# A change to a kernel

A Trainium2 kernel in raw Bass for eight cores. Each change is traced through the code before it is run; then its result is given, and at the end why.

## The inputs

From the reference program:

~~~python
D_MODEL = 1024
BATCH = 16
SEQ = 2048
DEPTH = 2
CHUNK = 64
Q_BLOCK = 128
N_MIXERS = 2
N_RET_LAYERS = (DEPTH + 1) // 2
N_MLA_LAYERS = DEPTH // 2
RMS_EPS = 1e-6
ROPE_THETA = 10000.0
RET_HEADS = D_MODEL // 256
RET_QK_DIM = 256
RET_V_DIM = 2 * D_MODEL // RET_HEADS
RET_GAMMA_BASE = -5.0
MLA_HEADS = D_MODEL // 128
MLA_Q_RANK = 384
MLA_KV_RANK = D_MODEL // 4
MLA_NOPE_DIM = 128
MLA_ROPE_DIM = 64
MLA_V_DIM = 128
MLA_QK_DIM = MLA_NOPE_DIM + MLA_ROPE_DIM
MASK_VALUE = -1e30
FFN_DIM = 2816
CONV_WIDTH = 3
kernel_name = "hybrid_retention_mla_convffn_trunk"
def setup_inputs(seed: int = 0) -> dict:
    key = jax.random.key(seed)
    ks = jax.random.split(key, 20)
    def dense(k, lead, fan_in, fan_out):
        return jax.random.normal(k, (lead, fan_in, fan_out), jnp.float32) * (fan_in ** -0.5)
    def gain(k, shape):
        return 1.0 + 0.01 * jax.random.normal(k, shape, jnp.float32)
    R, M, L = N_RET_LAYERS, N_MLA_LAYERS, DEPTH
    ret_in_width = 2 * RET_HEADS * RET_QK_DIM + 2 * RET_HEADS * RET_V_DIM
    mla_in_width = MLA_Q_RANK + MLA_KV_RANK + MLA_ROPE_DIM
    return {
        "x": jax.random.normal(ks[0], (BATCH, SEQ, D_MODEL), jnp.float32),
        "ret_norm": gain(ks[1], (R, D_MODEL)),
        "ret_w_in": dense(ks[2], R, D_MODEL, ret_in_width),
        "ret_gn": gain(ks[3], (R, RET_HEADS, RET_V_DIM)),
        "ret_w_out": dense(ks[4], R, RET_HEADS * RET_V_DIM, D_MODEL),
        "mla_norm": gain(ks[5], (M, D_MODEL)),
        "mla_w_in": dense(ks[6], M, D_MODEL, mla_in_width),
        "mla_q_norm": gain(ks[7], (M, MLA_Q_RANK)),
        "mla_w_qb": dense(ks[8], M, MLA_Q_RANK, MLA_HEADS * MLA_QK_DIM),
        "mla_kv_norm": gain(ks[9], (M, MLA_KV_RANK)),
        "mla_w_kvb": dense(ks[10], M, MLA_KV_RANK, MLA_HEADS * (MLA_NOPE_DIM + MLA_V_DIM)),
        "mla_q_head_norm": gain(ks[11], (M, MLA_QK_DIM)),
        "mla_k_head_norm": gain(ks[12], (M, MLA_QK_DIM)),
        "mla_w_out": dense(ks[13], M, MLA_HEADS * MLA_V_DIM, D_MODEL),
        "ffn_norm": gain(ks[14], (L, D_MODEL)),
        "ffn_w_in": dense(ks[15], L, D_MODEL, 2 * FFN_DIM),
        "ffn_conv_w": jax.random.normal(ks[16], (L, CONV_WIDTH, FFN_DIM), jnp.float32) * (CONV_WIDTH ** -0.5),
        "ffn_conv_b": 0.01 * jax.random.normal(ks[17], (L, FFN_DIM), jnp.float32),
        "ffn_w_out": dense(ks[18], L, FFN_DIM, D_MODEL),
    }
~~~

## The kernel

This version passes the check below. Parts that the changes do not touch are left out, as marked.

~~~python
import numpy as np
from contextlib import ExitStack, contextmanager
import concourse.bass as bass
import concourse.mybir as mybir
from concourse.bass_utils import run_bass_kernel_spmd
F32 = mybir.dt.float32
BF16 = mybir.dt.bfloat16
AF = mybir.ActivationFunctionType
ALU = mybir.AluOpType
D = 1024
S = 2048
NC8 = 8
EPS = 1e-6
THETA = 10000.0
FFN = 2816
NF = FFN // 128
# ... lines 17 to 24 left out
class WPack:
    def __init__(self):
        self.parts = []
        self.index = {}
        self.off = 0
    def add(self, name, arr3):
        a = np.ascontiguousarray(arr3, dtype=np.float32)
        assert a.shape[0] == 128
        n = int(np.prod(a.shape[1:]))
        assert n <= SLOT, (name, a.shape)
        self.index[name] = (self.off, tuple(a.shape[1:]))
        self.parts.append(a.reshape(-1))
        self.off += 128 * n
# ... lines 38 to 40 left out
    def add(name, kc, cols):
        nonlocal off
        idx[name] = (off, (kc, cols))
        off += 128 * kc * cols
# ... lines 45 to 61 left out
def pack_weights(inp):
# ... lines 63 to 73 left out
    for l in range(2):
# ... lines 75 to 78 left out
        for d in range(8):
            wp.add('f%do%d_0' % (l, d), _kt(wo[0:1408, d * 128:(d + 1) * 128]))
            wp.add('f%do%d_1' % (l, d), _kt(wo[1408:2816, d * 128:(d + 1) * 128]))
    mwi = inp['mla_w_in'][0]
    wp.add('mi0', _kt(mwi[:, 0:256])); wp.add('mi1', _kt(mwi[:, 256:512]))
    wp.add('mi2', _kt(np.concatenate([mwi[:, 512:704], np.zeros((1024, 64), np.float32)], axis=1)))
    wqb = inp['mla_w_qb'][0]
    for h in range(8):
        wp.add('mq%d' % h, _kt(np.concatenate([wqb[:, h * 192:(h + 1) * 192], np.zeros((384, 64), np.float32)], axis=1)))
    wkvb = inp['mla_w_kvb'][0].reshape(256, 8, 256)
    wp.add('mkn', _kt(np.ascontiguousarray(wkvb[:, :, 0:128]).reshape(256, 1024)))
    wp.add('mv', _kt(np.ascontiguousarray(wkvb[:, :, 128:256]).reshape(256, 1024)))
    mwo = inp['mla_w_out'][0]
    for h in range(8):
        wp.add('mo%d' % h, _kt(mwo[h * 128:(h + 1) * 128, :]))
    idx, tot = weight_index()
    assert tot == wp.off
    for k in idx:
        assert idx[k] == wp.index[k], k
# ... lines 98 to 104 stand in the diff
    p[:, P_RETGN:P_RETGN + 16] = _col(inp['ret_gn'][0].reshape(-1))
    p[:, P_MLAN:P_MLAN + 8] = _col(inp['mla_norm'][0])
    p[:, P_QN:P_QN + 3] = _col(inp['mla_q_norm'][0])
    p[:, P_KVN:P_KVN + 2] = _col(inp['mla_kv_norm'][0])
    p[:, P_QHN] = inp['mla_q_head_norm'][0][0:128]
    p[0:64, P_QHR] = inp['mla_q_head_norm'][0][128:192]
    p[:, P_KHN] = inp['mla_k_head_norm'][0][0:128]
    p[0:64, P_KHR] = inp['mla_k_head_norm'][0][128:192]
    for l in range(2):
        p[:, P_FFNN + 8 * l:P_FFNN + 8 * l + 8] = _col(inp['ffn_norm'][l])
# ... lines 115 to 141 stand in the diff
        misc[32 + i, 128 + i] = -1.0
# ... lines 143 to 153 stand in the diff
        self.eng = {'pe': nc.tensor, 'act': nc.scalar, 'dve': nc.vector, 'pool': nc.gpsimd, 'sp': nc.sync}
        self.semh = {}
        for e in self.eng:
            self.semh[e] = es.enter_context(nc.semaphore('sem_' + e))
        self.cnt = {e: 0 for e in self.eng}
        self.pend = {e: False for e in self.eng}
# ... lines 160 to 166 stand in the diff
                return
            k, v = tok
            if deps.get(k, 0) < v:
# ... lines 170 to 180 stand in the diff
        for k, v in deps.items():
            if k == e and e == 'pe':
                continue
            if seen.get(k, 0) >= v:
                continue
            if k in self.cnt:
                assert v <= self.cnt[k], ('future dependency', e, k, v, self.cnt[k])
            eng.wait_ge(self.semh[k], v)
            seen[k] = v
    def op(self, e, fn, reads=(), writes=(), signal=True):
        self._waits(e, reads, writes)
        ins = fn(self.eng[e])
        self.nops += 1
        if signal:
            self.cnt[e] += 1
            ins.then_inc(self.semh[e], 1)
            tok = (e, self.cnt[e]); self.pend[e] = False
        else:
            tok = (e, self.cnt[e] + 1); self.pend[e] = True
        for b in reads:
            b.r[e] = tok
        for b in writes:
            b.w = tok; b.r = {}
        return ins
    def dma(self, e, out, in_, reads=(), writes=(), **kw):
        tgt = writes[0]
        if tgt.dsem is None:
# ... lines 208 to 214 stand in the diff
        tok = (tgt.dsem, tgt.dcnt)
        for b in reads:
            b.r[tgt.dsem] = tok
        for b in writes:
# ... lines 219 to 227 stand in the diff
    def __init__(self):
        self.q = []; self.t = 0; self.n = 0
    def add(self, delay, fn, tag=0):
        self.n += 1
        self.q.append((self.t + delay, self.n, tag, fn))
    def tick(self):
        self.t += 1
        due = sorted([x for x in self.q if x[0] <= self.t], key=lambda x: (x[0], x[1]))
        self.q = [x for x in self.q if x[0] > self.t]
        for x in due:
            x[3]()
    def flush(self, maxtag=None):
        while True:
            sel = sorted([x for x in self.q if maxtag is None or x[2] <= maxtag], key=lambda x: (x[0], x[1]))
            if not sel:
                return
            self.q = [x for x in self.q if not (maxtag is None or x[2] <= maxtag)]
            for x in sel:
                x[3]()
class Rot:
    def __init__(self, items):
        self.items = list(items); self.i = 0
    def __call__(self):
        x = self.items[self.i % len(self.items)]; self.i += 1
        return x
def build_program(nseq=2, layers=('ret', 'ffn0', 'mla', 'ffn1')):
    nc = bass.Bass("TRN2", target_bir_lowering=False)
    widx, wtot = weight_index()
# ... lines 256 to 264 stand in the diff
        kb = KB(nc, es)
        uid = [0]
        def sb(name, shape, dt, stack=es):
            uid[0] += 1
            return stack.enter_context(nc.sbuf_tensor("%s_%d" % (name, uid[0]), shape, dt))
        xT = sb("xT", [128, 8, S], F32)
        xb = [Buf('x%d' % i) for i in range(4)]
        ob = [Buf('o%d' % i) for i in range(4)]
        ring = sb("ring", [128, RING, SLOT], BF16)
        ringb = [Buf('ring%d' % i) for i in range(RING)]
        prm = sb("prm_s", [128, NPRM], F32); prmb = Buf('prm')
        identb = sb("identb", [128, 128], BF16)
# ... lines 277 to 283 stand in the diff
        ring_i = [0]
        def wtile(name):
            off, (kc, cols) = widx[name]
            n = kc * cols
            slot = ring_i[0] % RING; ring_i[0] += 1
            src = wts[off:off + 128 * n].rearrange("(p n) -> p n", p=128)
            kb.dma('pool', ring[:, slot, 0:n], src, writes=[ringb[slot]], max_dma_last_dim=8192)
            return ring[:, slot, 0:n].rearrange("p (k c) -> p k c", k=kc), ringb[slot]
        @contextmanager
        def scope():
            with ExitStack() as st:
                yield st
                kb.barrier()
        def MM(out, lhsT, rhs, start, stop, reads, writes, signal=True):
            return kb.op('pe', lambda e: e.matmul(out, lhsT, rhs, start=start, stop=stop), reads, writes, signal)
        def ACT(out, in_, func, reads, writes, **kw):
            return kb.op('act', lambda e: e.activation(out=out, in_=in_, func=func, **kw), reads, writes)
        def TT(out, a, b, op, reads, writes):
            return kb.op('dve', lambda e: e.tensor_tensor(out=out, in0=a, in1=b, op=op), reads, writes)
# ... lines 303 to 320 stand in the diff
            for c in range(8):
                ACT(sqt[:, c % 2, :], xT[:, c, t0:t0 + 512], AF.Square, [xb[tile_i]], [sqtb[c % 2]])
                MM(ps, ones[:], sqt[:, c % 2, :], c == 0, c == 7, [sqtb[c % 2], constb], [psb])
            rms_rstd(ps, psb, D)
            for c in range(8):
                STT(hT[:, c, hcol0:hcol0 + 512], xT[:, c, t0:t0 + 512], prm[:, gain_col + c:gain_col + c + 1],
                    rstd[:], ALU.mult, ALU.mult, [xb[tile_i], prmb, rstdb], [hbuf])
        def ffn_layer(l, after_T0=None):
            with scope() as st:
                hT = sb("f_hT", [128, 8, S], BF16, st); hb = [[Buf('f_h%d_%d' % (i, c)) for c in range(8)] for i in range(4)]
                uT = sb("f_uT", [128, NF, 1024], BF16, st); ub = [Buf('f_u%d' % f) for f in range(NF)]
                halo = sb("f_halo", [128, 2, NF, 2], F32, st); halob = [[Buf('f_halo%d_%d' % (a, f)) for f in range(NF)] for a in range(2)]
                cbuf = sb("f_c", [128, 2, 512], F32, st); cb = [Buf('f_c0'), Buf('f_c1')]
                sbuf = sb("f_s", [128, 2, 512], F32, st); sbb = [Buf('f_s0'), Buf('f_s1')]
                sq8 = sb("f_sq8", [128, 8, 512], BF16, st); sq8b = Buf('f_sq8')
                rota = Rot([0, 1, 2]); rotg = Rot([3, 4, 5]); roty = Rot([6, 7])
                step = 0
                cw = lambda k, f: prm[:, P_CW + (l * 3 + k) * NF + f:P_CW + (l * 3 + k) * NF + f + 1]
                cbias = lambda f: prm[:, P_CB + l * NF + f:P_CB + l * NF + f + 1]
                gcol = P_FFNN + 8 * l
# ... lines 341 to 343 left out
                def norm_b(ti):
                    ps, psb = bank(6 + ti % 2)
# ... lines 346 to 357 left out
                for T in range(2):
                    for f in range(NF):
# ... lines 360 to 371 left out
                        for tt in range(2):
# ... lines 373 to 388 left out
                            if not (T == 0 and tt == 0):
                                STT(cc[:, 0:1], halo[:, 1 - hp, f, 1:2], cw(1, f), cc[:, 0:1], ALU.mult, ALU.add, [halob[1 - hp][f], prmb, cb[k]], [cb[k]])
                                STT(cc[:, 0:2], halo[:, 1 - hp, f, 0:2], cw(0, f), cc[:, 0:2], ALU.mult, ALU.add, [halob[1 - hp][f], prmb, cb[k]], [cb[k]])
                            ACT(sbuf[:, k, :], cc, AF.Silu, [cb[k]], [sbb[k]])
                            TT(uT[:, f, us], sbuf[:, k, :], pa, ALU.mult, [sbb[k], pab], [ub[f]])
                    for d in range(8):
                        wa, wab = wtile('f%do%d_0' % (l, d)); wb_, wbb = wtile('f%do%d_1' % (l, d))
                        for tt in range(2):
                            py, pyb = bank(roty())
                            us = slice(tt * 512, (tt + 1) * 512)
                            ts = slice(T * 1024 + tt * 512, T * 1024 + (tt + 1) * 512)
                            for kk in range(NF):
                                w, wbf = (wa, wab) if kk < 11 else (wb_, wbb)
                                MM(py, w[:, kk % 11, :], uT[:, kk, us], kk == 0, kk == NF - 1, [wbf, ub[kk]], [pyb],
                                   signal=(kk == NF - 1))
                            xi = xb[T * 2 + tt]
                            TT(xT[:, d, ts], xT[:, d, ts], py, ALU.add, [xi, pyb], [xi])
                    if T == 0 and after_T0 is not None:
                        after_T0()
# ... lines 408 to 548 stand in the diff
                ckvn = sb("m_ckvn", [128, 2, S], BF16, so); ckb = [Buf('m_ck%d' % i) for i in range(4)]
                KrT = sb("m_kr", [128, S], BF16, so); krb = [Buf('m_kr%d' % i) for i in range(4)]
                sqkr = sb("m_sqkr", [128, S], BF16, so); sqkrb = [Buf('m_sqkr%d' % i) for i in range(4)]
                mrope = sb("m_rope", [128, 2, S], F32, so); mropeb = Buf('m_rope')
# ... lines 553 to 558 stand in the diff
                    pr, prb = bank(pbank)
                    MM(pr, rotb[:], src_ap, True, True, [constb, src_buf], [prb])
                    return pr, prb
                def rope64_ew(src_ap, src_buf, pr, prb, dst_ap, dst_buf, ts):
                    TT(t12[:, 0, :], src_ap, mrope[:, 0, ts], ALU.mult, [src_buf, mropeb], [tb_[0]])
                    TT(t12[:, 1, :], pr, mrope[:, 1, ts], ALU.mult, [prb, mropeb], [tb_[1]])
                    TT(dst_ap, t12[:, 0, :], t12[:, 1, :], ALU.add, [tb_[0], tb_[1]], [dst_buf])
                with scope() as s1:
                    hT = sb("m_hT", [128, 8, S], BF16, s1); hb = [Buf('m_h%d' % i) for i in range(4)]
                    sq3 = sb("m_sq3", [128, 5, 512], BF16, s1); sq3b = Buf('m_sq3'); sq3c = Buf('m_sq3c')
                    rstd2 = sb("m_rstd2", [128, 512], F32, s1); rstd2b = Buf('m_rstd2')
                    for tt in range(4):
                        rmsnorm_tile(tt * 512, P_MLAN, hT, hb[tt], tt * 512, 6 + tt % 2)
                    wi = [wtile('mi0'), wtile('mi1'), wtile('mi2')]
                    for tt in range(4):
                        ts = slice(tt * 512, (tt + 1) * 512)
                        def proj(fcs):
                            for fc in fcs:
                                w, wbf = wi[fc // 2]; col = (fc % 2) * 128
                                for c in range(8):
                                    MM(psum[:, fc, :], w[:, c, col:col + 128], hT[:, c, ts], c == 0, c == 7, [wbf, hb[tt]], [pb[fc]],
                                       signal=(c == 7))
# ... lines 581 to 584 left out
                        pss, pssb = bank(6)
# ... lines 586 to 593 left out
                        pss, pssb = bank(7)
# ... lines 595 to 602 left out
                for G in range(2):
                    with scope() as s2:
# ... lines 605 to 611 left out
                        P = sb("m_P", [128, 3, 512], BF16, s2); Pb = [Buf('m_P0'), Buf('m_P1'), Buf('m_P2')]
# ... lines 613 to 617 left out
                        dq = Defer()
                        def qchain(h, tt, qp):
                            ts = slice(tt * 512, (tt + 1) * 512)
                            wq, wqb_ = wtile('mq%d' % h); cb0 = 0
# ... lines 622 to 624 left out
                            for c in range(3):
                                MM(pqr, wq[:, c, cb0 + 128:cb0 + 256], cqn[:, c, ts], c == 0, c == 2, [wqb_, cqb[tt]], [pqrb],
                                   signal=(c == 2))
# ... lines 628 to 630 left out
                            def stB():
                                pss, pssb = bank(7)
# ... lines 633 to 703 left out
                        for hl in range(4):
                            h = 4 * G + hl; qp = hl % 2
                            hstep = 0
                            for it in range(4):
                                i0 = it * 512
                                njb = 4 * it + 4
                                def emit_S(jb, i0=i0, it=it):
                                    c0 = max(jb * 128 - i0, 0); N = 512 - c0; ilo = i0 + c0
                                    ps, psb = bank(rots())
                                    MM(ps[:, 0:N], KnT[:, hl, jb * 128:(jb + 1) * 128], QnT[:, qp, ilo:ilo + N], True, False,
                                       [knb[hl][jb // 4], qnb[qp][it]], [psb], signal=False)
                                    diag = jb >= 4 * it
                                    MM(ps[:, 0:N], KrT[:, jb * 128:(jb + 1) * 128], QrT[:, qp, ilo:ilo + N], False, not diag,
                                       [krb[jb // 4], qrb[qp][it]], [psb], signal=not diag)
                                    if diag:
                                        MM(ps[:, 0:128], identb[:], negmb[:], False, True, [constb], [psb])
                                    return ps, psb
                                pend = [emit_S(0), emit_S(1)]
                                for jb in range(njb):
# ... lines 723 to 725 left out
                                    c0 = max(jb * 128 - i0, 0); N = 512 - c0
# ... lines 727 to 742 left out
                            if hl % 2 == 1:
                                wo0 = wtile('mo%d' % (h - 1)); wo1 = wtile('mo%d' % h)
                                for it in range(4):
                                    i0 = it * 512
                                    for d in range(8):
                                        py, pyb = bank(roty())
# ... lines 749 to 759 left out
        kb.barrier()
        tmpst.close()
        def x_load(s, tt):
            ts = slice(tt * 512, (tt + 1) * 512)
            kb.dma('sp', xT[:, :, ts], xin[s][:, :, ts], writes=[xb[tt]])
        def x_store(s, tt):
            ts = slice(tt * 512, (tt + 1) * 512)
# ... lines 767 to 792 left out
        kb.wait_all('sp', ob)
        kb.wait_all('act', ob)
    return nc
_PROG = {}
def _get_prog(nseq, layers):
    key = (nseq, tuple(layers))
    if key not in _PROG:
        _PROG[key] = build_program(nseq, layers)
    return _PROG[key]
def kernel(**inp):
    inp = {k: np.asarray(v) for k, v in inp.items()}
    x = inp['x'].astype(np.float32, copy=False)
    B = x.shape[0]
    nseq = B // NC8
# ... lines 807 to 818 stand in the diff
    return np.ascontiguousarray(o.transpose(0, 3, 2, 1).reshape(B, S, D)).astype(np.float32, copy=False)
~~~

## The check

Each version is built for the chip and then run in the instruction-level simulator with its race detector on. The run must end, and the outputs must be finite and agree with the reference within bounds. A version can fail by a data race, a semaphore race, a deadlock, NaN or inf, wrong values, a read of memory that it has not written, or a refusal by the build. The simulator fills memory that was never written with NaN and refuses most reads of bytes that still belong to an earlier tile. The race detector takes semaphore waits and drains, with what follows from them, as order. Queue order serves between TensorE's matmuls and transposes, except in the row-tile case below; on another engine it does not order a compute instruction's write after an earlier compute instruction's read, whatever the distance. It also counts as data races, when nothing orders them, two engines on one PSUM bank and 32-partition quadrant, reads included; two matmuls from different row tiles of one tiling mode into one bank and quadrant; and two Pool instructions in which different Q7 cores both read or both write the same 16 partitions, the cores being counted from each operand's start partition. A wait on an engine's compute instruction covers its earlier compute instructions. Most reads of SBUF or PSUM bytes last written under another tensor's name are refused, padding included.

## Change 1, to the kernel above

~~~diff
--- before.py
+++ after.py
@@ -98,7 +98,9 @@
     return np.concatenate(wp.parts)
 P_RETN, P_RETGN, P_MLAN, P_QN, P_KVN, P_QHN, P_QHR, P_KHN, P_KHR, P_FFNN, P_CW, P_CB = (
     0, 8, 24, 32, 35, 37, 38, 39, 40, 41, 57, 57 + 132)
-NPRM = 57 + 132 + 44
+P_KDEC = 57 + 132 + 44
+NPRM = P_KDEC + 16
+GAM = [1.0 - 2.0 ** (-5.0 - h) for h in range(4)]
 def pack_params(inp):
     p = np.zeros((128, NPRM), np.float32)
     p[:, P_RETN:P_RETN + 8] = _col(inp['ret_norm'][0])
@@ -115,27 +117,33 @@
         for k in range(3):
             p[:, P_CW + (l * 3 + k) * NF:P_CW + (l * 3 + k + 1) * NF] = _col(inp['ffn_conv_w'][l, k])
         p[:, P_CB + l * NF:P_CB + (l + 1) * NF] = _col(inp['ffn_conv_b'][l])
+    for h in range(4):
+        for b in range(4):
+            p[:, P_KDEC + h * 4 + b] = GAM[h] ** (511.0 - 128 * b - np.arange(128))
     return p
 def const_tables():
     pos = np.arange(S, dtype=np.float64)
     inv = THETA ** (-np.arange(128, dtype=np.float64) / 128.0)
     ang = inv[:, None] * pos[None, :]
-    rrope = np.stack([np.cos(ang), np.sin(ang)], axis=1).astype(np.float32)
+    rtab = np.zeros((4, 4, 128, 4, 512), np.float64)
+    for h in range(4):
+        dec = (256.0 ** -0.5) * GAM[h] ** (1.0 + np.arange(512))
+        for it in range(4):
+            c, s = np.cos(ang[:, it * 512:(it + 1) * 512]), np.sin(ang[:, it * 512:(it + 1) * 512])
+            rtab[h, it] = np.stack([c * dec, s * dec, c, s], axis=1)
+    rtab = rtab.astype(np.float32)
     inv = THETA ** (-np.arange(32, dtype=np.float64) / 32.0)
     ang = np.concatenate([inv, inv])[:, None] * pos[None, :]
     mrope = np.zeros((128, 2, S), np.float32)
     mrope[0:64] = np.stack([np.cos(ang), np.sin(ang)], axis=1).astype(np.float32)
-    dtab = np.zeros((4, 128, S), np.float64)
     p = np.arange(128)[:, None]
-    m = np.arange(S)[None, :]
+    n = np.arange(512)[None, :]
+    ptab = np.zeros((4, 128, 512), np.float64)
     for h in range(4):
-        lg = np.log1p(-2.0 ** (-5.0 - h))
-        t = np.exp(lg * (m - p).astype(np.float64))
-        md = np.arange(128)[None, :]
-        allowed = (p // 64) <= (md // 64)
-        t[:, 0:128] = np.where(allowed, np.exp(lg * np.abs(md - p)), 0.0)
-        dtab[h] = t * (256.0 ** -0.5)
-    dtab = dtab.astype(np.float32)
+        lg = np.log(GAM[h])
+        e = np.where(n < 128, np.abs(p - n) - n - 1.0, -p - 1.0)
+        ptab[h] = np.where((p // 64) <= (n // 64), np.exp(lg * e), 0.0)
+    ptab = ptab.astype(np.float32)
     misc = np.zeros((128, 512), np.float32)
     misc[:, 0:128] = ((p // 64) <= (np.arange(128)[None, :] // 64)).astype(np.float32)
     for i in range(32):
@@ -143,11 +151,11 @@
         misc[i, 128 + 32 + i] = 1.0
     misc[:, 256:384] = np.eye(128, dtype=np.float32)
     misc[:, 384:512] = np.where(misc[:, 0:128] > 0, 0.0, -30000.0)
-    return rrope, mrope, dtab, misc
+    return rtab, mrope, ptab, misc
 class Buf:
-    __slots__ = ('name', 'w', 'r', 'dsem', 'dcnt')
-    def __init__(self, name):
-        self.name = name; self.w = None; self.r = {}; self.dsem = None; self.dcnt = 0
+    __slots__ = ('name', 'w', 'r', 'dsem', 'dcnt', 'one')
+    def __init__(self, name, one=False):
+        self.name = name; self.w = None; self.r = {}; self.dsem = None; self.dcnt = 0; self.one = one
 class KB:
     def __init__(self, nc, es):
         self.nc = nc; self.es = es
@@ -160,7 +168,7 @@
         self.seen = {e: {} for e in self.eng}
         self.bar = {}
         self.nops = 0
-    def _waits(self, e, reads, writes):
+    def _waits(self, e, reads, writes, dma=False):
         deps = {}
         def add(tok):
             if tok is None:
@@ -170,11 +178,15 @@
                 deps[k] = v
         for b in reads:
             add(b.w)
+            if b.one:
+                for t in b.r.values():
+                    if t[0] != e:
+                        add(t)
         for b in writes:
             add(b.w)
             for t in b.r.values():
                 add(t)
-        if e != 'pool':
+        if e != 'pool' or not dma:
             for k, v in self.bar.items():
                 add((k, v))
         eng = self.eng[e]; seen = self.seen[e]
@@ -208,7 +220,7 @@
             self.nsem = getattr(self, 'nsem', 0) + 1
             tgt.dsem = 'd%d_%s' % (self.nsem, tgt.name)
             self.semh[tgt.dsem] = self.es.enter_context(self.nc.semaphore(tgt.dsem))
-        self._waits(e, reads, writes)
+        self._waits(e, reads, writes, True)
         ins = self.eng[e].dma_start(out=out, in_=in_, **kw)
         tgt.dcnt += 16
         ins.then_inc(self.semh[tgt.dsem], 16)
@@ -219,9 +231,19 @@
             b.w = tok; b.r = {}
         return ins
     def barrier(self):
-        for e in ('pe', 'act', 'dve'):
+        for e in ('pe', 'act', 'dve', 'pool'):
             assert not self.pend[e], e
             self.bar[e] = self.cnt[e]
+    def handoff(self, new, old):
+        toks = {}
+        for b in old:
+            for t in [b.w] + list(b.r.values()):
+                if t is not None and toks.get(t[0], 0) < t[1]:
+                    toks[t[0]] = t[1]
+        for b in new:
+            for k, v in toks.items():
+                if k not in b.r or b.r[k][1] < v:
+                    b.r[k] = (k, v)
     def wait_all(self, e, bufs):
         self._waits(e, bufs, ())
 class Defer:
@@ -256,9 +278,9 @@
     xin = nc.dram_tensor("xin", [nseq, 128, 8, S], F32, kind="ExternalInput").ap()
     wts = nc.dram_tensor("wts", [wtot], F32, kind="ExternalInput").ap()
     prm_d = nc.dram_tensor("prm", [128, NPRM], F32, kind="ExternalInput").ap()
-    rrope_d = nc.dram_tensor("rrope", [128, 2, S], F32, kind="ExternalInput").ap()
+    rtab_d = nc.dram_tensor("rtab", [4, 4, 128, 4, 512], F32, kind="ExternalInput").ap()
     mrope_d = nc.dram_tensor("mrope", [128, 2, S], F32, kind="ExternalInput").ap()
-    dtab_d = nc.dram_tensor("dtab", [4, 128, S], F32, kind="ExternalInput").ap()
+    ptab_d = nc.dram_tensor("ptab", [4, 128, 512], F32, kind="ExternalInput").ap()
     misc_d = nc.dram_tensor("misc", [128, 512], F32, kind="ExternalInput").ap()
     xout = nc.dram_tensor("xout", [nseq, 128, 8, S], F32, kind="ExternalOutput").ap()
     with ExitStack() as es:
@@ -277,7 +299,7 @@
         negmb = sb("negmb", [128, 128], BF16)
         ones = sb("ones", [128, 128], BF16); constb = Buf('const')
         psum = es.enter_context(nc.psum_tensor("psum", [128, 8, 512], F32))
-        pb = [Buf('ps%d' % i) for i in range(8)]
+        pb = [Buf('ps%d' % i, True) for i in range(8)]
         kb.dma('sp', prm[:], prm_d, writes=[prmb])
         kb.op('dve', lambda e: e.memset(ones[:], 1.0), writes=[constb])
         rotb = sb("rotb", [128, 128], BF16)
@@ -303,18 +325,19 @@
         def STT(out, in0, scalar, in1, op0, op1, reads, writes):
             return kb.op('dve', lambda e: e.scalar_tensor_tensor(out=out, in0=in0, scalar=scalar, in1=in1,
                                                                  op0=op0, op1=op1), reads, writes)
+        def PTT(out, a, b, op, reads, writes):
+            return kb.op('pool', lambda e: e.tensor_tensor(out=out, in0=a, in1=b, op=op), reads, writes)
         def RECIP(out, in_, reads, writes):
             return kb.op('dve', lambda e: e.reciprocal(out=out, in_=in_), reads, writes)
         def bank(i):
             return psum[:, i, :], pb[i]
         sqt = sb("sqt", [128, 2, 512], BF16); sqtb = [Buf('sqt0'), Buf('sqt1')]
         rstd = sb("rstd", [128, 512], F32); rstdb = Buf('rstd')
-        lnb_t = sb("lnb", [128, 512], F32); lnbb = Buf('lnb')
         def rms_rstd(ps_ap, ps_buf, nfeat, npart=128, out=None, outb=None):
             if out is None:
                 out, outb = rstd, rstdb
-            ACT(lnb_t[0:npart, :], ps_ap, AF.Ln, [ps_buf], [lnbb], bias=EPS, scale=1.0 / nfeat)
-            ACT(out[0:npart, :], lnb_t[0:npart, :], AF.Exp, [lnbb], [outb], scale=-0.5)
+            ACT(out[0:npart, :], ps_ap, AF.Ln, [ps_buf], [outb], bias=EPS, scale=1.0 / nfeat)
+            ACT(out[0:npart, :], out[0:npart, :], AF.Exp, [outb], [outb], scale=-0.5)
         def rmsnorm_tile(t0, gain_col, hT, hbuf, hcol0, pbank):
             tile_i = t0 // 512
             ps, psb = bank(pbank)
@@ -408,141 +431,184 @@
         def ret_layer():
             with scope() as st:
                 hT = sb("r_hT", [128, 8, S], BF16, st); hb = [Buf('r_h%d' % i) for i in range(4)]
-                rope = sb("r_rope", [128, 2, S], F32, st); ropeb = Buf('r_rope')
-                dt_ = sb("r_dt", [128, S], F32, st); dtb = Buf('r_dt')
+                rt = sb("r_rt", [128, 2, 4, 512], F32, st); rtb = [Buf('r_rt0'), Buf('r_rt1')]
+                pt = sb("r_pt", [128, 512], F32, st); ptb = Buf('r_pt')
                 qT = sb("r_q", [128, 2, S], BF16, st); qb = [Buf('r_q%d' % i) for i in range(4)]
                 kT = sb("r_k", [128, 2, S], BF16, st); kbf = [Buf('r_k%d' % i) for i in range(4)]
                 vt = sb("r_v", [128, 16, 512], BF16, st); vb = [Buf('r_v%d' % i) for i in range(16)]
-                t12 = sb("r_t", [128, 2, 512], F32, st); tb_ = [Buf('r_t0'), Buf('r_t1')]
-                P = sb("r_P", [128, 2, 512], BF16, st); Pb = [Buf('r_P0'), Buf('r_P1')]
-                sg = sb("r_sg", [128, 2, 4, 512], BF16, st); sgb = [Buf('r_sg0'), Buf('r_sg1')]
-                sqn = sb("r_sqn", [128, 4, 512], BF16, st); sqnv = [Buf('r_sqn%d' % i) for i in range(4)]
-                wv_ = sb("r_w", [128, 512], F32, st); wvb = Buf('r_w')
+                sg = sb("r_sg", [128, 2, 4, 512], BF16, st); sgb = [[Buf('r_sg%d_%d' % (i, c)) for c in range(4)] for i in range(2)]
                 u = sb("r_u", [128, 2, 4, 512], BF16, st); ub = [Buf('r_u0'), Buf('r_u1')]
-                dq = Defer()
+                stb = sb("r_stb", [128, 3, 2, 512], BF16, st); stbb = [Buf('r_stb%d' % i) for i in range(3)]
                 scr = sb("r_scr", [128, 2], F32, st); scrb = Buf('r_scr')
-                kb.dma('sp', rope[:], rrope_d, writes=[ropeb])
+                work = sb("r_work", [128, 2, 4, 512], F32, st)
+                ab = [[Buf('r_ab%d_%d' % (i, j)) for j in range(2)] for i in range(2)]
+                w16 = work[:].bitcast(BF16)
+                ktok = [w16[:, 0, :, 0:256], w16[:, 0, :, 256:512]]; ktokb = [Buf('r_kt0'), Buf('r_kt1')]
+                sst = work[:, 1, 0:2, :]; sstb = Buf('r_sst')
+                sqn = [w16[:, 0, vc, 0:512] for vc in range(4)]; sqnb = [Buf('r_sqn%d' % i) for i in range(4)]
+                P = [w16[:, 0, k, 512:1024] for k in range(4)]; Pb = [Buf('r_P%d' % i) for i in range(4)]
+                tg = work[:, 1]; tgb = [Buf('r_tg%d' % i) for i in range(4)]
+                b_rope = [x for y in ab for x in y]
+                b_state = ktokb + [sstb]
+                b_tile = sqnb + Pb + tgb
                 for tt in range(4):
                     rmsnorm_tile(tt * 512, P_RETN, hT, hb[tt], tt * 512, 6 + tt % 2)
-                rotp = Rot([0, 1, 2, 3, 4, 5])
-                rots = Rot([4, 5]); rotx = Rot([6, 7])
-                pcnt = [0]
-                gw = {}
-                def gproj(h, it, par, groups, banks=None):
-                    evs = []
+                rotq = Rot([0, 2, 4]); rotp = Rot([0, 1, 2, 3, 4, 5]); roty = Rot([6, 7])
+                tiles = [(h, it) for h in range(4) for it in range(4)]
+                todo = []
+                def ypop(n):
+                    for _ in range(min(n, len(todo))):
+                        todo.pop(0)()
+                def project_qk(h):
+                    kb.handoff(b_rope, b_tile)
+                    wq, wqb = wtile('rq%d' % h); wk, wkb = wtile('rk%d' % h)
+                    n = 0
+                    for it in range(4):
+                        ts = slice(it * 512, (it + 1) * 512)
+                        par = it % 2
+                        kb.dma('sp', rt[:, par], rtab_d[h, it], writes=[rtb[par]])
+                        for w, wbf, dst, dstb, t0 in ((wq, wqb, qT, qb, 0), (wk, wkb, kT, kbf, 2)):
+                            b0 = rotq(); pp = psum[:, b0:b0 + 2, :]; ppb = [pb[b0], pb[b0 + 1]]
+                            for half in range(2):
+                                for c in range(8):
+                                    MM(psum[:, b0 + half, :], w[:, c, half * 128:(half + 1) * 128], hT[:, c, ts], c == 0, c == 7,
+                                       [wbf, hb[it]], [pb[b0 + half]], signal=(c == 7))
+                            k = n % 2; n += 1
+                            A = work[:, k, 0:2, :]; B = work[:, k, 2:4, :]
+                            TT(A, pp, rt[:, par, t0:t0 + 1, :].to_broadcast([128, 2, 512]), ALU.mult, ppb + [rtb[par]], [ab[k][0]])
+                            TT(B, pp, rt[:, par, t0 + 1:t0 + 2, :].to_broadcast([128, 2, 512]), ALU.mult, ppb + [rtb[par]], [ab[k][1]])
+                            PTT(dst[:, 0, ts], A[:, 0, :], B[:, 1, :], ALU.subtract, ab[k], [dstb[it]])
+                            PTT(dst[:, 1, ts], A[:, 1, :], B[:, 0, :], ALU.add, ab[k], [dstb[it]])
+                            ypop(1)
+                def project_v(h):
+                    kb.handoff(b_state, b_rope)
+                    wva, wvab = wtile('rv%da' % h); wvb_, wvbb = wtile('rv%db' % h)
+                    def vblocks(it):
+                        for tb in range(it * 4, it * 4 + 4):
+                            bi = rotp(); pv, pvb = bank(bi)
+                            for half, (w, wbf) in enumerate(((wva, wvab), (wvb_, wvbb))):
+                                for c in range(8):
+                                    MM(pv[:, half * 256:(half + 1) * 256], hT[:, c, tb * 128:(tb + 1) * 128], w[:, c, :],
+                                       c == 0, c == 7, [wbf, hb[it]], [pvb], signal=(c == 7))
+                            ACT(vt[:, tb, :], pv, AF.Copy, [pvb], [vb[tb]])
+                    def turn(it):
+                        for pair in range(2):
+                            bi = rotp(); pt_, ptb_ = bank(bi)
+                            for j in range(2):
+                                blk = it * 4 + pair * 2 + j
+                                for c in range(2):
+                                    MM(pt_[:, j * 256 + c * 128:j * 256 + (c + 1) * 128], kT[:, c, blk * 128:(blk + 1) * 128], identb[:],
+                                       True, True, [kbf[it], constb], [ptb_], signal=(j == 1 and c == 1))
+                            for j in range(2):
+                                b = pair * 2 + j
+                                ACT(ktok[it % 2][:, b, :], pt_[:, j * 256:(j + 1) * 256], AF.Identity, [ptb_, prmb], [ktokb[it % 2]],
+                                    scale=prm[:, P_KDEC + h * 4 + b:P_KDEC + h * 4 + b + 1])
+                    def state(it):
+                        g512 = float(GAM[h] ** 512)
+                        for c in range(2):
+                            bi = rotp(); ps, psb = bank(bi)
+                            for b in range(4):
+                                MM(ps, ktok[it % 2][:, b, c * 128:(c + 1) * 128], vt[:, it * 4 + b, :], b == 0, b == 3,
+                                   [ktokb[it % 2], vb[it * 4 + b]], [psb], signal=(b == 3))
+                            if it == 0:
+                                kb.op('dve', lambda e: e.tensor_copy(out=sst[:, c, :], in_=ps), [psb], [sstb])
+                                ACT(stb[:, 0, c, :], ps, AF.Copy, [psb], [stbb[0]])
+                            elif it == 1:
+                                STT(sst[:, c, :], sst[:, c, :], g512, ps, ALU.mult, ALU.add, [sstb, psb], [sstb])
+                                ACT(stb[:, 1, c, :], sst[:, c, :], AF.Copy, [sstb], [stbb[1]])
+                            else:
+                                STT(stb[:, 2, c, :], sst[:, c, :], g512, ps, ALU.mult, ALU.add, [sstb, psb], [stbb[2]])
+                    vblocks(0); turn(0); vblocks(1); state(0); turn(1); vblocks(2); state(1); turn(2); vblocks(3); state(2)
+                def gates(h, it, par, groups, banks):
                     if (h, it) not in gw:
                         gw.clear()
                         gw[(h, it)] = (wtile('rg%da' % h), wtile('rg%db' % h))
-                    (wga, wgab), (wgb_, wgbb) = gw[(h, it)]
-                    i0 = it * 512
                     for gc in groups:
-                        w, wbf = (wga, wgab) if gc < 2 else (wgb_, wgbb)
-                        bi = rotx() if banks is None else banks[gc]
-                        pg, pgb = bank(bi)
+                        w, wbf = gw[(h, it)][gc // 2]
+                        pg, pgb = bank(banks[gc])
                         for c in range(8):
-                            MM(pg, w[:, c, (gc % 2) * 128:(gc % 2 + 1) * 128], hT[:, c, i0:i0 + 512], c == 0, c == 7,
+                            MM(pg, w[:, c, (gc % 2) * 128:(gc % 2 + 1) * 128], hT[:, c, it * 512:(it + 1) * 512], c == 0, c == 7,
                                [wbf, hb[it]], [pgb], signal=(c == 7))
-                        evs.append(lambda pg=pg, pgb=pgb, gc=gc: ACT(sg[:, par, gc, :], pg, AF.Silu, [pgb], [sgb[par]]))
-                    return evs
-                tiles = [(h, it) for h in range(4) for it in range(4)]
+                        evs.append(lambda pg=pg, pgb=pgb, gc=gc: ACT(sg[:, par, gc, :], pg, AF.Silu, [pgb], [sgb[par][gc]]))
+                gw = {}
+                evs = []
+                def flush_gates():
+                    for ev in evs:
+                        ev()
+                    evs.clear()
                 for h in range(4):
-                    kb.dma('sp', dt_[:], dtab_d[h], writes=[dtb])
-                    for nm, dst, dstb in (('rq%d' % h, qT, qb), ('rk%d' % h, kT, kbf)):
-                        w, wbf = wtile(nm)
-                        for tt in range(4):
-                            ts = slice(tt * 512, (tt + 1) * 512)
-                            p1, p1b = bank(rotp()); p2, p2b = bank(rotp())
-                            for c in range(8):
-                                MM(p1, w[:, c, 0:128], hT[:, c, ts], c == 0, c == 7, [wbf, hb[tt]], [p1b], signal=(c == 7))
-                            for c in range(8):
-                                MM(p2, w[:, c, 128:256], hT[:, c, ts], c == 0, c == 7, [wbf, hb[tt]], [p2b], signal=(c == 7))
-                            cs = rope[:, 0, ts]; sn = rope[:, 1, ts]
-                            TT(t12[:, 0, :], p1, cs, ALU.mult, [p1b, ropeb], [tb_[0]])
-                            TT(t12[:, 1, :], p2, sn, ALU.mult, [p2b, ropeb], [tb_[1]])
-                            TT(dst[:, 0, ts], t12[:, 0, :], t12[:, 1, :], ALU.subtract, [tb_[0], tb_[1]], [dstb[tt]])
-                            TT(t12[:, 0, :], p2, cs, ALU.mult, [p2b, ropeb], [tb_[0]])
-                            TT(t12[:, 1, :], p1, sn, ALU.mult, [p1b, ropeb], [tb_[1]])
-                            TT(dst[:, 1, ts], t12[:, 0, :], t12[:, 1, :], ALU.add, [tb_[0], tb_[1]], [dstb[tt]])
-                            dq.tick()
-                    dq.flush()
-                    wva, wvab = wtile('rv%da' % h); wvb_, wvbb = wtile('rv%db' % h)
-                    for tb in range(16):
-                        pv, pvb = bank(rotp())
-                        for half, (w, wbf) in enumerate(((wva, wvab), (wvb_, wvbb))):
-                            for c in range(8):
-                                MM(pv[:, half * 256:(half + 1) * 256], hT[:, c, tb * 128:(tb + 1) * 128], w[:, c, :],
-                                   c == 0, c == 7, [wbf, hb[tb // 4]], [pvb], signal=(c == 7))
-                        ACT(vt[:, tb, :], pv, AF.Copy, [pvb], [vb[tb]])
+                    kb.dma('sp', pt[:], ptab_d[h], writes=[ptb])
+                    project_qk(h)
+                    project_v(h)
+                    kb.handoff(b_tile, b_state)
                     if h == 0:
-                        for gc in range(4):
-                            for ev in gproj(0, 0, 0, [gc]):
-                                ev()
+                        gates(0, 0, 0, range(4), {0: 4, 1: 5, 2: 6, 3: 7})
+                        flush_gates()
+                        ACT(scr[:, 0:1], ones[:, 0:1], AF.Ln, [constb], [scrb])
                     for it in range(4):
                         g = h * 4 + it; par = g % 2
                         i0 = it * 512
-                        njb = 4 * it + 4
-                        def emit_S(jb):
-                            c0 = max(jb * 128 - i0, 0); N = 512 - c0; ilo = i0 + c0
-                            bi = rots()
-                            ps, psb = bank(bi)
+                        ts = slice(i0, i0 + 512)
+                        def scores(r):
+                            N = 512 - 128 * r; ilo = i0 + 128 * r
+                            ps, psb = bank(4 + r % 2)
                             for c in range(2):
-                                MM(ps[:, 0:N], kT[:, c, jb * 128:(jb + 1) * 128], qT[:, c, ilo:ilo + N], c == 0, c == 1,
-                                   [kbf[jb // 4], qb[it]], [psb], signal=(c == 1))
-                            return ps, psb
-                        nxt = emit_S(0)
-                        for jb in range(njb):
-                            ps, psb = nxt
-                            if jb + 1 < njb:
-                                nxt = emit_S(jb + 1)
-                            c0 = max(jb * 128 - i0, 0); N = 512 - c0; ilo = i0 + c0
-                            k = pcnt[0] % 2; pcnt[0] += 1
-                            doff = ilo - jb * 128
-                            TT(P[:, k, 0:N], ps[:, 0:N], dt_[:, doff:doff + N], ALU.mult, [psb, dtb], [Pb[k]])
-                            if jb == njb - 2:
-                                ACT(scr[:, 0:1], ones[:, 0:1], AF.Ln, [constb], [scrb])
-                            dq.tick()
+                                MM(ps[:, 0:N], kT[:, c, ilo:ilo + 128], qT[:, c, ilo:i0 + 512], c == 0, c == 1,
+                                   [kbf[it], qb[it]], [psb], signal=(c == 1))
+                            STT(P[r][:, 0:N], ps[:, 0:N], float(GAM[h] ** (-128 * r)), pt[:, 0:N], ALU.mult, ALU.mult,
+                                [psb, ptb], [Pb[r]])
+                        def values(r):
+                            c0 = 128 * r
                             for vc in range(4):
-                                MM(psum[:, vc, c0:c0 + N], vt[:, jb, vc * 128:(vc + 1) * 128], P[:, k, 0:N], jb == 0, jb == njb - 1,
-                                   [vb[jb], Pb[k]], [pb[vc]], signal=(vc == 3))
-                        dq.flush(maxtag=g - 2)
+                                MM(psum[:, vc, c0:512], vt[:, it * 4 + r, vc * 128:(vc + 1) * 128], P[r][:, 0:512 - c0],
+                                   it == 0 and r == 0, r == 3, [vb[it * 4 + r], Pb[r]], [pb[vc]], signal=(vc == 3))
+                        scores(0); scores(1)
+                        if it > 0:
+                            for vc in range(4):
+                                for c in range(2):
+                                    MM(psum[:, vc, :], stb[:, it - 1, c, vc * 128:(vc + 1) * 128], qT[:, c, ts], c == 0, False,
+                                       [stbb[it - 1], qb[it]], [pb[vc]], signal=(c == 1))
+                        ypop(2)
+                        values(0); scores(2); values(1); scores(3)
+                        ypop(2)
+                        values(2); values(3)
                         nx = tiles[g + 1] if g + 1 < 16 else None
-                        gb = {0: 6, 1: 4, 2: 5, 3: 6}
-                        evs = gproj(nx[0], nx[1], 1 - par, [0], gb) if nx else []
+                        gb = {0: 4, 1: 5, 2: 6, 3: 4}
+                        for vc in range(4):
+                            ACT(sqn[vc], psum[:, vc, :], AF.Square, [pb[vc]], [sqnb[vc]])
+                            gcol = P_RETGN + h * 4 + vc
+                            STT(tg[:, vc, :], psum[:, vc, :], prm[:, gcol:gcol + 1], sg[:, par, vc, :], ALU.mult, ALU.mult,
+                                [pb[vc], prmb, sgb[par][vc]], [tgb[vc]])
+                        ypop(2)
+                        if nx:
+                            gates(nx[0], nx[1], 1 - par, [0, 1], gb)
                         pss, pssb = bank(7)
                         for vc in range(4):
-                            ACT(sqn[:, vc, :], psum[:, vc, :], AF.Square, [pb[vc]], [sqnv[vc]])
+                            MM(pss, ones[:], sqn[vc], vc == 0, vc == 3, [sqnb[vc], constb], [pssb], signal=(vc == 3))
+                        rms_rstd(pss, pssb, 512)
                         for vc in range(4):
-                            MM(pss, ones[:], sqn[:, vc, :], vc == 0, vc == 3, [sqnv[vc], constb], [pssb], signal=(vc == 3))
-                        rms_rstd(pss, pssb, 512)
+                            PTT(u[:, par, vc, :], tg[:, vc, :], rstd[:], ALU.mult, [tgb[vc], rstdb], [ub[par]])
                         if nx:
-                            evs += gproj(nx[0], nx[1], 1 - par, [1], gb)
-                            evs += gproj(nx[0], nx[1], 1 - par, [2], gb)
-                        for ev in evs:
-                            ev()
-                        for vc in range(4):
-                            TT(wv_[:], sg[:, par, vc, :], rstd[:], ALU.mult, [sgb[par], rstdb], [wvb])
-                            gcol = P_RETGN + h * 4 + vc
-                            STT(u[:, par, vc, :], psum[:, vc, :], prm[:, gcol:gcol + 1], wv_[:], ALU.mult, ALU.mult,
-                                [pb[vc], prmb, wvb], [ub[par]])
-                        if nx:
-                            for ev in gproj(nx[0], nx[1], 1 - par, [3], gb):
-                                ev()
-                        dq.tick()
+                            gates(nx[0], nx[1], 1 - par, [2], gb)
+                            flush_gates()
+                            gates(nx[0], nx[1], 1 - par, [3], gb)
+                            flush_gates()
+                            ACT(scr[:, 0:1], ones[:, 0:1], AF.Ln, [constb], [scrb])
+                        ypop(2)
                         wo = {}
-                        def ychunk(d, h=h, i0=i0, it=it, par=par, wo=wo):
+                        def ychunk(d, h=h, ts=ts, it=it, par=par, wo=wo):
                             key = 'a' if d < 4 else 'b'
                             if key not in wo:
                                 wo[key] = wtile('ro%d%s' % (h, key))
                             w, wbf = wo[key]
-                            py, pyb = bank(rotx())
+                            py, pyb = bank(roty())
                             for vc in range(4):
                                 MM(py, w[:, vc, (d % 4) * 128:(d % 4 + 1) * 128], u[:, par, vc, :], vc == 0, vc == 3,
                                    [wbf, ub[par]], [pyb], signal=(vc == 3))
-                            TT(xT[:, d, i0:i0 + 512], xT[:, d, i0:i0 + 512], py, ALU.add, [xb[it], pyb], [xb[it]])
-                        late = (4 * nx[1] + 4 + 1) if (nx and nx[0] == h) else 4
+                            TT(xT[:, d, ts], xT[:, d, ts], py, ALU.add, [xb[it], pyb], [xb[it]])
                         for d in range(8):
-                            dq.add(1 + d // 2 if d < 6 else late, (lambda d=d, f=ychunk: f(d)), tag=g)
-                dq.flush()
+                            todo.append(lambda d=d, f=ychunk: f(d))
+                ypop(len(todo))
         def mla_layer():
             with scope() as so:
                 cqn = sb("m_cqn", [128, 3, S], BF16, so); cqb = [Buf('m_cq%d' % i) for i in range(4)]
@@ -553,6 +619,7 @@
                 rstdk = sb("m_rstdk", [128, 16, 4], F32, so); rstdkb = Buf('m_rstdk')
                 rtk = sb("m_rtk", [128, 16, 4], F32, so); rtkb = Buf('m_rtk')
                 xg = sb("m_xg", [128, 512], BF16, so); xgb = Buf('m_xg')
+                lnb_t = sb("m_lnb", [128, 512], F32, so); lnbb = Buf('m_lnb')
                 t12 = sb("m_t", [128, 2, 512], F32, so); tb_ = [Buf('m_t0'), Buf('m_t1')]
                 kb.dma('sp', mrope[:], mrope_d, writes=[mropeb])
                 def rope64_mm(src_ap, src_buf, pbank):
@@ -807,12 +874,12 @@
     xl = np.ascontiguousarray(x.reshape(B, S, 8, 128).transpose(0, 3, 2, 1))
     wts = pack_weights(inp)
     prm = pack_params(inp)
-    rrope, mrope, dtab, misc = const_tables()
+    rtab, mrope, ptab, misc = const_tables()
     nc = _get_prog(nseq, ('ret', 'ffn0', 'mla', 'ffn1'))
     in_maps = []
     for c in range(NC8):
-        in_maps.append({"xin": xl[c * nseq:(c + 1) * nseq], "wts": wts, "prm": prm, "rrope": rrope,
-                        "mrope": mrope, "dtab": dtab, "misc": misc})
+        in_maps.append({"xin": xl[c * nseq:(c + 1) * nseq], "wts": wts, "prm": prm, "rtab": rtab,
+                        "mrope": mrope, "ptab": ptab, "misc": misc})
     res = run_bass_kernel_spmd(nc, in_maps, core_ids=list(range(NC8)))
     outs = [np.asarray(r["xout"]) for r in res.results]
     o = np.concatenate(outs, axis=0)
~~~

### Trace

1. The hunks in order.
   - Params: `P_KDEC` adds 16 columns and `GAM` is new.
   - Tables: `rtab` [4,4,128,4,512] replaces `rrope`; `ptab` [4,128,512] replaces `dtab`.
   - `Buf` gains `one`, and `_waits` gains `dma` and a readers rule for `one`. `dma` passes True, `barrier` adds pool, and `handoff` is new.
   - DRAM declarations follow the tables. `pb` gets `one=True`, and `PTT` runs on Pool.
   - `rms_rstd` drops `lnb_t`, which moves to `m_lnb` in the MLA.
   - `ret_layer` is rewritten with an aliased `work` region, a state recurrence and a `todo` list.
   - The host map is renamed.

2. Mathematics of scores. q carries 256^-0.5·g^(1+n), with n the position in the 512 tile. For block r, key offset p and query column n' of the slice give query position 128r+n'. The decay wanted is g^(n'-p) beyond the diagonal. The product is g^(1+128r+n')·g^(-128r)·g^(-p-1) = g^(n'-p). On the diagonal, e = |p-n|-n-1 gives g^|p-n|. The mask `(p//64) <= (n//64)` is true for all n≥128. Both match the old table.

3. Mathematics of state. `P_KDEC` is g^(511-128b-p). The state after tile it is the sum of k·v·g^(511-m). A query n in the next tile needs g^(512+n-m), and q supplies g^(n+1), so the product is right. The update `S*g512 + ps` covers it=1. For it=2 the STT writes bf16 `stb` slot 2 straight as `sst*g512 + ps`, with `sst` holding the state through tile 1. `stb[it-1]` serves it=1,2,3, so slots 0,1,2 suffice. Range: the smallest decay is g=0.96875 to the 512th, about 9e-8. `ptab` is at most g^-128, about 58, and times g^-384 (2e5) is finite. bf16 and fp32 hold the exponents, and relative precision is unchanged.

4. Orientation. `ktok` comes from `kT[:, c, blk]` as lhsT with the identity: out = kT_blk.T, that is [token, feature]. The state matmul has lhsT `ktok` [token, 128 features] and rhs `vt` [token, 512], so out is [feature, v]. The cross term has lhsT `stb[..., vc*128..]` [feature, v] and rhs qT, giving [v, query], the layout of `psum[:, vc]`. `identb` is written outside the printed lines but belongs to the passing code. The cos/sin mapping is A = (q1·c, q2·c), B = (q1·s, q2·s); dst0 = A0−B1 and dst1 = A1+B0, as before.

5. Accumulation flags. For it=0, `values(0)` starts each bank vc with start True over columns 0..511. Later r write c0:512 with start False, and stop falls at r=3. For it>0 the c==0 state matmul starts the full bank. In `turn`, four start=True writes to disjoint columns of one bank each complete in one matmul, so clearing bits loses nothing. The readers wait on the last signal.

6. PSUM banks under `one`. `_waits` for a read of a `pb` Buf adds other engines' reads, which orders the ACT Square against the DVE STT. Does the reverse order hold? ACT reads bank vc and records r['act']; STT then waits for it. The next writer waits on both. In `state` it==0, `tensor_copy` reads and then the ACT copy waits on it. The rope TTs read two banks on DVE and list both Bufs. The pe write then waits on r['dve'], whose dict keeps the latest token. In-order counts cover the earlier ones.

7. Is a non-signalled PE token ever waited on before its increment? Each run of bank writes ends in a signal before a reader waits. In `gates`, `signal=(c==7)`. In `turn`, the j=0 matmuls are unsignalled and j=1,c=1 signals before any ACT. In `vblocks`, half 0's c==7 signals. `ypop` runs after complete signalled runs, though the groups in banks 0 to 3 may still be open. `kb.handoff` copies tokens: a token from an unsignalled op could be future, but every point has a signal behind it. `barrier` asserts no pend on pool; PTT always signals.

8. Aliasing of `work`, in bytes per partition. `work` is [2,4,512] F32, so 16 KiB. w16 from `bitcast(BF16)` doubles the last dim to [128,2,4,1024]. `ktok` takes w16[0], all four rows, columns 0:256 and 256:512. `sst` is work[1,0:2]. `sqn` is w16[0,vc,0:512] and P is w16[0,k,512:1024]. `tg` is work[1]. Rope uses both halves. The phases are rope, state and tile, joined by the handoffs (rope after tile, state after rope, tile after state). Is state to rope transitive? Tile Bufs receive the state tokens only in r, and a write to a tile Buf clears r after waiting on them. All twelve tile Bufs are written in each head, so the chain holds.

9. Does the tile phase follow the rope phase where state did not touch it? P occupies w16 512:1024, which is work[0,k,256:512] in fp32. That region was last read by PTT on Pool in rope. `b_tile` receives tokens from `b_state`, whose r held the rope tokens until written. After writing, `ktokb.w` is an ACT token and r a PE token, so Pool tokens are gone from P's own deps. Does the wait chain cover them? ACT's first `ktok` write waited for the DVE and Pool tokens of every rope Buf, because handoff gave them all. The PE state matmul waited on that ACT. `b_tile` holds ktok's w (ACT) and r (PE), and `sst`'s tokens. A P writer on DVE waits on ACT and PE, so it follows Pool's rope reads transitively. DVE's own `sst` write waited too.

10. Handoff onto readers: `sst` is read by ACT at it=1 and by DVE at it=2. Its w is the it=1 DVE token and r holds act and dve. The tokens are copied, and DVE waits on its own counter, since only pe self-deps are skipped. `tg` row 2/3 at work[1,2:4] was B of slot k=1, covered as in step 9.

11. Names. "Most reads of SBUF or PSUM bytes last written under another tensor's name are refused": all aliases live in one tensor `r_work`, so the name is the same. Each phase writes before reading: ktok blocks b=0..3 are all written by `turn`, `sst` c=0,1 at it=0, and P[r][0:N] reads only written N. The bf16 bitcast view changes dtype on the same tensor.

12. Pool operands. `PTT` reads SBUF A, B, `tg`, `rstd` and writes bf16 `dst`, `u`; none is PSUM. Cores: partitions 0..127 in every operand, so core k keeps its own 16. Waits: the non-DMA Pool path now honours `bar`. The Pool DMA for weights skips `bar` as before; the `ring` is persistent. `wtile` DMAs sit behind the PTTs in the Pool queue. Could a deadlock form? A PTT waits on a DVE TT, which needs PE, which needs wq/wk, issued earlier in the Pool program. `ypop(1)` requests `ro` weights after the PTT, whose producers precede it in program order. Every wait targets an earlier emitted token (asserted for the engine counters), so no cycle arises.

13. Deferred ychunks and ring slots. `wtile` is called lazily for key 'a' at d=0 and 'b' at d=4, while chunks are popped across later calls. The slot must not be reused before use. RING is in left-out lines. Head boundary: after tile (h,3), todo holds 8, and `ypop(2)` before its ychunks are added pops the previous ones. Per tile the pops are 2+2+2+2=8, and 8 are added. In project_qk eight `ypop(1)` drain them. Between d=0 and d=3 in a tile, wtile gets g a,b, so reuse distance is small: `ro a`, then `rg a`, `rg b` (gates after the third pop), then `ro b` at d=4. Order: d0,d1 | d2,d3 | d4,d5 (loads b) | gates | d6,d7. So 'a' is finished before others load, and 'b' sees two loads. `rg` weights for (h,it): 'rg' loads at gates [0,1], then `ypop` comes after [3]; reuse is near. In project_qk, wq and wk then ro a, ro b: four loads, with wk used to the end. wq needs distance 3. RING≥4 is needed. MLA's `wi` holds three at once, proving RING≥3 only; with RING=3, wq's slot would be overwritten by the fourth load. The line is left out. Old code popped ychunks inside the rq loop with `rk` loaded later, so it settles nothing.

14. u and sg lifetimes. `u[par]` of tile g is read by chunks popped in project_qk or by the four pops of g+1, which writes u[1-par], so no clash. `sg[1-par]` is written by gates during g, while its readers were g-1's STTs, tracked per chunk. `gb` bank 4 serves gc 0 and 3: gc 3 is issued after `flush_gates`, so its event for gc 0 is emitted first. Bank 6 for gc 2 shares with roty, and its evacuation is emitted before the next pop. gc 0,1 have no pop before the flush. Bank 7 for pss shares with roty; `ypop(2)` evacuates beforehand.

15. `gw` and `evs` are defined after `gates` but before any call. The closures `scores` use h, it at once. The ychunk lambda binds f and d. `kb.op('dve', lambda ...)` runs immediately. `ypop` at the end lies inside the scope or just after it.
   The last line `ypop(len(todo))` is indented at the `for h` level, inside `with scope()`, so it precedes the barrier.

16. Space, old to new. Removed: rope 16 KiB, dt 8, t12 4, P 2, sqn 4, w 2, lnb 2 = 38 KiB. Added: rt 16, pt 2, stb 6, work 16 = 40, plus 64 bytes. The ret layer nets about +2 KiB. ret's total: xT 64, hT 32, rt 16, pt 2, qT 8, kT 8, vt 16, sg 8, u 8, stb 6, work 16 = 184, plus sqt 2, rstd 2, prm about 1, consts 1, and ring RING·SLOT·2. SLOT is at least 2048 (rq is 8×256), so 4 KiB a slot: four give 206 KiB, with NPRM·4 = 996 bytes and four 256-byte constants. The Trainium skill's SBUF page gives about 208 KiB usable. FFN: xT 64+hT 32+uT 44+cbuf 4+sbuf 4+sq8 8 is smaller. MLA keeps lnb by relocation, net +64 bytes. RING=4 fits: 64+32+16+2+8+8+16+8+8+6+16+2+2+16 = 204 KiB, plus 1024+996+8 bytes, about 206. A fifth slot would make 210 and be refused.

17. Does the ring tracking itself catch reuse in step 13? `wtile` writes `ringb[slot]`, whose r only holds emitted readers, so a later reader would see the new weights. At RING=4: slots wq 0, wk 1, ro a 2, ro b 3; all survive. In project_v, rva, rvb load at 0 and 1. The h==0 gates load two more.

18. ACT with `scale=prm[...]` AP and AF.Identity is legal as a [P,1] pointer. STT with broadcast-free operands has one PSUM input. The `to_broadcast` TT pairs PSUM [128,2,512] across two banks with SBUF; a VectorE instruction reading two banks is allowed by the skill's errata page. Write-after-read of `rt[par]` by the DMA waits on DVE. `rtb` reuse at head change follows the same Buf.

19. In-place Exp in `rms_rstd` waits on ACT's own Ln token, since self-deps are kept. `rstd` is then read by Pool, and the next Ln waits for Pool's r token.

20. Forecast: a pass is likely. The riskiest access is the aliased `work`, closed by `kb.handoff(b_tile, b_state)` and its siblings. Residual doubt rests on the unseen `RING` and the tight space.

Verdict before the run: it passes the check (chance of passing: 73 in 100).

### Result

The version passed the check. It also gave the right result on a Trainium2 chip.

## Why change 1 passed

A near version failed with a data race:

~~~text
PsumBankConflict: PSUM bank conflict (core 0): DVE READ(psum) and the earlier Activation READ(psum) both use PSUM bank 4, partitions 0-31, and nothing orders them: the earlier instruction is Activation instruction #53 and engine DVE is only synchronized with Activation instructions through #48.
Prior Instruction I-708 : ACT Activation out=[dt.bfloat16@r_stb_19_set:[[3072, 128], [1, 512]]] in=[dt.float32@psum_set+2048:[[4096, 128], [1, 512]], 0, 1, 0] func=ActivationFunctionType.Copy  update:S[sem_act]++1
Current Instruction I-706 : DVE TensorCopy out=[dt.float32@r_work_21_set+2048:[[4096, 128], [1, 512]]] in=[dt.float32@psum_set+2048:[[4096, 128], [1, 512]]]  update:S[sem_dve]++1
~~~

From that version to this one:

~~~diff
--- before.py
+++ after.py
@@ -154,7 +154,7 @@
     return rtab, mrope, ptab, misc
 class Buf:
-    __slots__ = ('name', 'w', 'r', 'dsem', 'dcnt')
-    def __init__(self, name):
-        self.name = name; self.w = None; self.r = {}; self.dsem = None; self.dcnt = 0
+    __slots__ = ('name', 'w', 'r', 'dsem', 'dcnt', 'one')
+    def __init__(self, name, one=False):
+        self.name = name; self.w = None; self.r = {}; self.dsem = None; self.dcnt = 0; self.one = one
 class KB:
     def __init__(self, nc, es):
@@ -179,4 +179,8 @@
         for b in reads:
             add(b.w)
+            if b.one:
+                for t in b.r.values():
+                    if t[0] != e:
+                        add(t)
         for b in writes:
             add(b.w)
@@ -296,5 +300,5 @@
         ones = sb("ones", [128, 128], BF16); constb = Buf('const')
         psum = es.enter_context(nc.psum_tensor("psum", [128, 8, 512], F32))
-        pb = [Buf('ps%d' % i) for i in range(8)]
+        pb = [Buf('ps%d' % i, True) for i in range(8)]
         kb.dma('sp', prm[:], prm_d, writes=[prmb])
         kb.op('dve', lambda e: e.memset(ones[:], 1.0), writes=[constb])
~~~

The easiest place to break is a PSUM bank that two engines only read. In `state(0)`, `tensor_copy` on DVE and `ACT(stb[:, 0, c, :], ps, AF.Copy, ...)` read the same bank. Both depend on the PE write, but ordinary read tracking adds only `b.w`, so nothing orders the two reads. The PSUM skill page forbids this: a ScalarE read and a VectorE read of one bank and quadrant at once raise a collision.

`pb` is now built with `True`, and `if b.one:` adds other engines' read tokens. The ACT copy therefore waits for the DVE copy.

The near version lacks exactly these lines. Its message names that pair: I-706 TensorCopy into `r_work`, I-708 Activation into `r_stb`, both from `psum_set+2048`, which is 4 × 512 elements, so bank 4. `rotp` confirms it: `vblocks(0)` takes 0 to 3, `turn(0)` 4 and 5, `vblocks(1)` 0 to 3, and `state(0)` starts at 4.

The tile's `AF.Square` and `STT` on `psum[:, vc, :]` need the same rule. In the old kernel that STT used `wv_`, computed from `rstd`, which depended on every Square through the `pss` matmuls. The new `tg` STT drops that path, so only the `one` rule orders it. A race there without the rule is not run.

The trace in hindsight. The forecast was right. Step 6 decided it: it applies the `one` rule to Square against STT and to the `state` copies, the pair in the near version's message. Step 20 instead names the aliased `work` as the riskiest access; steps 8 to 10 close that through the `handoff` calls.

Step 13 is false where it says "then `ro b` at d=4" after `rg a`, `rg b`. The third `ypop(2)` runs d4, d5 and loads `ro b` before `gates(...)` loads the two `rg` tiles; the same step later lists this order correctly.

Steps 13, 16 and 17 rested on the unprinted `RING` and `SLOT`. The pass settles that the ring reuse and the space hold.

To carry over. When a change lets VectorE and ScalarE both read a PSUM bank, or removes a data path that ordered such reads, check for a wait between the two reads as well as after the matmul.
